# Adaptive-norm hybrid block: differential attention and retention heads, gated output projection

A Trainium2 kernel in Tile, and a series of changes to it. Each change is traced through the code, then its result is given.

The kernel loads `x` and `ctx`, takes RMS statistics, keeps the activations by k-tile in `raws`, and turns each k-tile into high and low `F32R` halves in `hs` once its modulation is known. The modulation of the first `K1` k-tiles is summed by `Ada` on the tensor engine while `SUnit`s sum the key and value columns of the heads in `sheads`; `Ada2` accumulates the rest on the vector engine while `first_parts` sums further partial projections, which pass through `p_dram`. `rests` then completes each head over its remaining k-tiles, with attention or retention and the gate accumulation as background steps, and an output projection follows. The tiles `raws`, `hs`, `acc`, `ring`, `graw` and `gacc` share the 39 slots of tag `a4`, PSUM is split into six `mm` and two `aux` banks, and split weights rotate through three slots each of `raw`, `whi` and `wlo`. Tile derives the semaphores from the tiles' accesses and gives out slots tag by tag.

## The inputs

The reference program's inputs, by name, type and shape:

~~~text
x: float32 [1, 256, 4096]
c: float32 [1, 4096]
ctx: float32 [1, 256, 4096]
c_ctx: float32 [4096]
norm_w: float32 [1, 4096]
ada_w: float32 [1, 4096, 12288]
ada_b: float32 [1, 12288]
w_in: float32 [1, 4096, 14336]
diff_q_norm_w: float32 [1, 128]
diff_k_norm_w: float32 [1, 128]
diff_lambda_q1: float32 [1, 128]
diff_lambda_k1: float32 [1, 128]
diff_lambda_q2: float32 [1, 128]
diff_lambda_k2: float32 [1, 128]
diff_subln_w: float32 [1, 256]
ret_decay_fwd: float32 [1, 8]
ret_decay_bwd: float32 [1, 8]
ret_norm_w: float32 [1, 256]
w_out: float32 [1, 4096, 4096]
~~~

## The kernel

This version passes the check below. Parts that the changes do not touch are left out, as marked.

~~~python
import math
from contextlib import ExitStack, nullcontext
import numpy as np
import concourse.bass as bass
import concourse.tile as tile
from concourse import mybir
from concourse._compat import with_exitstack
F32 = mybir.dt.float32
F32R = mybir.dt.float32r
AF = mybir.ActivationFunctionType
ALU = mybir.AluOpType
AX = mybir.AxisListType
PSUM = bass.MemoryType.PSUM
DRAM = bass.MemoryType.DRAM
P = 128
D = 4096
KT = D // P
L = 256
LC = 256
HA = 8
HB = 8
DK = 128
DV = 256
O_DQ, O_DK, O_DV, O_DG = 0, 2048, 4096, 6144
O_RQ, O_RK, O_RV, O_RG = 8192, 9216, 10240, 12288
EPS = 1e-6
LAM_INIT = 0.8 - 0.6 * math.exp(-0.3 * 0)
QK_SCALE = DK ** -0.5
C_ID, C_SEL, C_J, C_COS, C_SIN, C_END = 0, 128, 130, 514, 770, 1026
CHUNKS = [1, 1] + [2] * 4
K1 = sum(CHUNKS)
LATER = [2, 4, 4, 4, 4, 4]
FILL = 0.9
T_COL = 0.457e-3
T_STEP = {2: 1.49, 4: 2.55}
LEAD = 0.3
NS = 8
ADAB = 6
RAWB = 3
SLOTS = 39
def const_table():
    t = np.zeros((P, C_END), np.float32)
    t[:, C_ID:C_ID + P] = np.eye(P, dtype=np.float32)
    t[:, C_J:C_J + 384] = np.arange(-128, 256, dtype=np.float32)[None, :] - np.arange(P, dtype=np.float32)[:, None]
    n = np.arange(L)
    row = (n // 64).astype(np.float32)
    col = (n % 64).astype(np.float32)
    inv = (np.float32(10000.0) ** (-np.arange(0, 64, 2, dtype=np.float32) / np.float32(64))).astype(np.float32)
    ar = row[:, None] * inv
# ... lines 50 to 58 left out
    for v in range(2):
        for r in range(4):
            t[32 * r + v, C_SEL + v] = 1.0
    return t
@with_exitstack
def hybrid_kernel(es, tc, x, c, ctx, c_ctx, norm_w, ada_w, ada_b, w_in, q_norm_w, k_norm_w,
# ... lines 65 to 72 left out
    cpool = es.enter_context(tc.tile_pool(name="consts", bufs=1, side="left"))
    wpool = es.enter_context(tc.tile_pool(name="w", bufs=2, side="left"))
    a4 = es.enter_context(tc.tile_pool(name="a4", bufs=SLOTS, side="right"))
    mmp = es.enter_context(tc.tile_pool(name="mm", bufs=6, space=PSUM))
    aux = es.enter_context(tc.tile_pool(name="aux", bufs=2, space=PSUM))
    dram = es.enter_context(tc.tile_pool(name="dram", bufs=1, space=DRAM))
    o_dram = dram.tile([HA, P, 2, L], F32, name="o_dram")
    g_dram = dram.tile([1, D], F32, name="g_dram")
    p_dram = {}
    for k in "AB":
        for h in range(8):
            for i in range(3):
                p_dram[f"{k}{h}", i] = dram.tile([P, 2, 512 if k == "A" else 384], F32, name=f"p_dram{k}{h}_{i}")
    def aux_tile(shape, name):
        return aux.tile(shape, F32, name=name, tag="aux")
    def mm_tile(name):
        return mmp.tile([P, 512], F32, name=name, tag="mm")
    tab = cpool.tile([P, C_J], F32, name="tab")
# ... lines 91 to 93 left out
    cT = cpool.tile([P, 2, KT], F32, name="cT")
    modbias = cpool.tile([P, KT, 4], F32, name="modbias")
    nwT = cpool.tile([P, KT], F32, name="nwT")
    ones = cpool.tile([P, P], F32, name="ones")
    nc.vector.memset(ones, 1.0)
    onesr = cpool.tile([P, 32], F32R, name="onesr")
    nc.scalar.copy(onesr, ones[:, 0:32])
    mhalf = cpool.tile([P, 16], F32, name="mhalf")
    nc.vector.memset(mhalf, -0.5)
    neg_lam = cpool.tile([P, 1], F32, name="neg_lam")
    lg = cpool.tile([P, 2, HB], F32, name="lg")
    lg256 = cpool.tile([P, 2, HB], F32, name="lg256")
    def transpose(out_ap, in_ap):
        nc.tensor.transpose(out_ap, in_ap, ident[:in_ap.shape[0], :in_ap.shape[0]])
    raws = [None] * (KT // 2)
    hs = [None] * KT
    def h_hi(kt, a, b):
        return hs[kt][:, 0, a:b]
    def h_lo(kt, a, b):
        return hs[kt][:, 1, a:b]
    def load_x(src, i):
        xt = a4.tile([P, 2, 512], F32, name=f"x{i}", tag="a4")
        nc.sync.dma_start(xt, src[:, i * 512:(i + 1) * 512].rearrange("(r p) n -> p r n", p=P))
        return xt
    NX = D // 512
    xts = [load_x(x, i) for i in range(NX)] + [load_x(ctx, i) for i in range(NX)]
    ada_cm = tc.tile_pool(name="ada", bufs=1, side="left")
    adap = ada_cm.__enter__()
    cpad = adap.tile([P, 2 * KT + 32], F32, name="cpad")
    class Carve:
        def __init__(self, t):
            self.t, self.o = t, 0
        def tile(self, shape, dtype, name=None):
            n = int(np.prod(shape[1:]))
            a = self.t[0:shape[0], self.o:self.o + n]
            self.o += n
            if len(shape) == 3:
                a = a.rearrange("p (a b) -> p a b", a=shape[1])
            return a if dtype == F32 else a.bitcast(dtype)
    if True:
        sp = Carve(wpool.tile([P, 512], F32, name="setup0", tag="wlo", bufs=3))
        cr = sp.tile([64, P], F32, name="cr")
        nc.scalar.dma_start(cr[0:32], c[0].rearrange("(k p) -> k p", p=P))
        nc.scalar.dma_start(cr[32:64], c_ctx.rearrange("(k p) -> k p", p=P))
        st = sp.tile([P, P], F32, name="st")
        nc.scalar.dma_start(st[0:96], ada_b[0].rearrange("(k p) -> k p", p=P))
        nc.scalar.dma_start(st[96:128], norm_w[0].rearrange("(k p) -> k p", p=P))
        ce = sp.tile([64, P], F32, name="ce")
# ... lines 142 to 163 left out
    def ada_load(c0, cn, k0, name):
        n, m = cn * P, 4 // cn
        t = adap.tile([P, m, 2, n], F32, name=name, tag="adaw", bufs=ADAB)
        for s in range(2):
            nc.sync.dma_start(t[:, :, s], ada_w[k0 * P:(k0 + m) * P, s * D + c0 * P:s * D + c0 * P + n]
                              .rearrange("(k p) n -> p k n", p=P))
        return [t[:, k].rearrange("p s n -> p (s n)") for k in range(m)]
    class Ada:
        def __init__(self):
            self.pos = 0
            self.pa = None
            self.loaded = []
        def load(self):
            p = self.pos + len(self.loaded)
            if p >= len(ada_units):
                return
            j, u0, nk = ada_units[p]
            tiles = []
            for k0 in range(u0, u0 + nk, 4 // CHUNKS[j]):
                tiles += ada_load(c0s[j], CHUNKS[j], k0, f"ada{j}_{k0}")
            self.loaded.append(tiles)
        def unit(self):
            j, u0, nk = ada_units[self.pos]
            n = CHUNKS[j] * P
            if not self.loaded:
                self.load()
            tiles = self.loaded.pop(0)
# ... lines 191 to 194 left out
            for i, k in enumerate(range(nk - 1, -1, -1)):
                g, kt = k % 4, u0 + k
                with nullcontext() if prev is None else tc.issue_after(prev):
                    m = nc.tensor.matmul(self.pa[32 * g:32 * (g + 1), :], cpad[:, 2 * kt:2 * kt + 32], tiles[k],
                                         start=(u0 == 0 and i < 4), stop=(u0 + nk == KT and i >= nk - 4),
                                         tile_position=None)
                prev = m.ins if hasattr(m, "ins") else m
# ... lines 202 to 204 left out
        def finish(self, j):
            cn = CHUNKS[j]
            n = cn * P
            ms = adap.tile([P, 2 * n], F32, name=f"ms{j}", tag="hm")
            nc.scalar.copy(ms, self.pa)
            pm = aux_tile([P, cn, 4], f"pm{j}")
            for k in range(cn):
                for s in range(2):
                    nc.tensor.matmul(pm[:, k, 2 * s:2 * s + 2], ms[:, s * n + k * P:s * n + (k + 1) * P], sel,
                                     start=True, stop=True)
            modulate(c0s[j], cn, pm)
    def modulate(k0, cn, pm):
        md = adap.tile([P, cn, 4], F32, name=f"md{k0}", tag="md")
        nc.vector.tensor_tensor(md, pm, modbias[:, k0:k0 + cn, :], op=ALU.add)
        nc.vector.tensor_tensor(md[:, :, 2:4], md[:, :, 2:4],
                                nwT[:, k0:k0 + cn].unsqueeze(2).broadcast_to([P, cn, 2]), op=ALU.mult)
        for k in range(cn):
            kt = k0 + k
            raw = raws[kt // 2][:, kt % 2]
            t = adap.tile([P, 512], F32, name=f"hm{kt}", tag="hm")
            for s in range(2):
                a, b = s * 256, (s + 1) * 256
                nc.vector.scalar_tensor_tensor(t[:, a:b], raw[:, a:b], md[:, k, 2 + s:3 + s], rbc[:, a:b],
                                               op0=ALU.mult, op1=ALU.mult)
            hs[kt] = a4.tile([P, 2, 512], F32R, name=f"h{kt}", tag="a4")
            for s in range(2):
                a, b = s * 256, (s + 1) * 256
                sh = md[:, k, s:s + 1]
                nc.scalar.activation(h_hi(kt, a, b), t[:, a:b], AF.Identity, bias=sh)
                nc.vector.scalar_tensor_tensor(h_lo(kt, a, b), t[:, a:b], sh, h_hi(kt, a, b).bitcast(F32),
                                               op0=ALU.add, op1=ALU.subtract)
    class Ada2:
        def __init__(self):
            self.work = []
            c0 = K1
            for cn in LATER:
                self.work += [(c0, cn, k) for k in range(0, KT, 4 // cn)]
                c0 += cn
            self.ahead = []
            self.avail = K1
            self.credit = 0.0
            self.it = self.steps()
            self.cost = 0.0
            self.done = False
        def load(self):
            if len(self.ahead) < len(self.work):
                c0, cn, k = self.work[len(self.ahead)]
                self.ahead.append(ada_load(c0, cn, k, f"ada2_{c0}_{k}"))
        def steps(self):
            for _ in range(ADAB - 1):
                self.load()
            for i, (c0, cn, k0) in enumerate(self.work):
                n = cn * P
                if k0 == 0:
                    acc = [a4.tile([P, 2 * n], F32, name=f"acc{c0}_{v}", tag="a4") for v in range(2)]
                for k, w in enumerate(self.ahead[i]):
                    for v in range(2):
                        cv = cT[:, v, k0 + k:k0 + k + 1]
                        if k0 + k == 0:
                            nc.vector.tensor_scalar(acc[v], w, cv, None, op0=ALU.mult)
                        else:
                            nc.vector.scalar_tensor_tensor(acc[v], w, cv, acc[v], op0=ALU.mult, op1=ALU.add)
                    yield T_STEP[cn]
                self.load()
                if i + 1 == len(self.work) or self.work[i + 1][0] != c0:
                    pm = aux_tile([P, cn, 4], f"pm2_{c0}")
                    for q in range(cn):
                        for s in range(2):
                            for v in range(2):
                                nc.tensor.matmul(pm[:, q, 2 * s + v:2 * s + v + 1],
                                                 acc[v][:, s * n + q * P:s * n + (q + 1) * P], ones[:, 0:1],
                                                 start=True, stop=True)
                    modulate(c0, cn, pm)
                    self.avail = c0 + cn
                    yield cn * 2.0 + 1.0
        def spend(self, us):
            self.credit += us
            while self.credit > 0 and not self.done:
                try:
                    self.credit -= next(self.it)
                except StopIteration:
                    self.done = True
    ada = Ada()
    rbc = adap.tile([P, 512], F32, name="rbc")
    pr = aux_tile([P, 512], "pr")
    for half in range(2):
        ss = adap.tile([P, 2, NX], F32, name=f"ss{half}", tag="ss")
        for i in range(NX):
            xt = xts[half * NX + i]
            for r in range(2):
                junk = wpool.tile([P, 512], F32, name=f"junk{half}_{i}_{r}", tag="raw", bufs=RAWB)
                nc.scalar.activation(junk, xt[:, r], AF.Square, accum_out=ss[:, r, i:i + 1])
            for q in range(2):
                g = 2 * i + q
                if half == 0:
                    raws[g] = a4.tile([P, 2, 512], F32, name=f"xr{g}", tag="a4")
# ... lines 301 to 306 left out
        rs = adap.tile([P, 2], F32, name=f"rs{half}", tag="rs", bufs=2)
        nc.vector.reduce_sum(rs, ss, axis=AX.X)
        nc.vector.tensor_scalar(rs, rs, 1.0 / D, EPS, op0=ALU.mult, op1=ALU.add)
        nc.gpsimd.tensor_tensor(rs, rs, mhalf[:, 0:2], op=ALU.pow)
        for r in range(2):
            rt = 2 * half + r
            dg = adap.tile([P, P], F32, name=f"dg{rt}", tag="hm")
            nc.vector.tensor_scalar(dg, ident, rs[:, r:r + 1], None, op0=ALU.mult)
            nc.tensor.matmul(pr[:, rt * P:(rt + 1) * P], ones, dg, start=True, stop=True)
        ada.load()
    ada.load()
    nc.scalar.copy(rbc, pr)
    def prep(w_ap, segs, kt0, nk, name):
        ncol = sum(s[1] for s in segs)
        raw = wpool.tile([P, nk, ncol], F32, name="raw" + name, tag="raw", bufs=RAWB)
        o = 0
        for off, wd in segs:
            nc.sync.dma_start(raw[:, :, o:o + wd],
                              w_ap[kt0 * P:(kt0 + nk) * P, off:off + wd].rearrange("(k p) n -> p k n", p=P))
            o += wd
        hi = wpool.tile([P, nk, ncol], F32R, name="whi" + name, tag="whi", bufs=3)
        lo = wpool.tile([P, nk, ncol], F32R, name="wlo" + name, tag="wlo", bufs=3)
        nc.scalar.copy(hi, raw)
        nc.vector.tensor_tensor(lo, raw, hi.bitcast(F32), op=ALU.subtract)
        return [(hi[:, k], lo[:, k]) for k in range(nk)]
    def mm_unit(ps, ncol, xhi, xlo, w, nk, first, last, mid):
        for k in range(nk):
            hi, lo = w[k]
            if k > 0 and mid is not None:
                mid()
            for r, pt in enumerate(ps):
                a, b = xhi(k, r), xlo(k, r)
                f = first and k == 0
                e = last and k == nk - 1
                nc.tensor.matmul(pt[:, :ncol], a, hi, start=f, stop=False)
                nc.tensor.matmul(pt[:, :ncol], a, lo, start=False, stop=False)
                nc.tensor.matmul(pt[:, :ncol], b, hi, start=False, stop=e)
    def a_segs(h):
        return ([(O_DK + 256 * h, 256), (O_DV + 256 * h, 256)], [(O_DQ + 256 * h, 256), (O_DG + 256 * h, 256)])
    def b_segs(h):
        return ([(O_RK + 128 * h, 128), (O_RV + 256 * h, 256)], [(O_RQ + 128 * h, 128), (O_RG + 256 * h, 256)])
    class Unit:
        def __init__(self, segs, kt0, nk, ps_get, name, first, last, nrt, w_ap=None, xs=None, after=None, before=None):
            self.__dict__.update(locals())
            self.w = None
        def prepare(self):
            if self.w is None:
                self.w = prep(w_in if self.w_ap is None else self.w_ap, self.segs, self.kt0, self.nk, self.name)
        def run(self, mid=None):
            self.prepare()
            if self.before is not None:
                self.before()
            ncol = sum(s[1] for s in self.segs)
# ... lines 360 to 365 left out
            mm_unit(self.ps_get(), ncol, xhi, xlo, self.w, self.nk, self.first, self.last, mid)
            if self.after is not None:
                self.after()
    def run_units(units):
        it = iter(units)
        nxt = next(it, None)
        if nxt is not None:
            nxt[0].prepare()
        while nxt is not None:
            (u, post), nxt = nxt, next(it, None)
            if nxt is not None:
                nxt[0].prepare()
            u.run()
            post()
    class Bank:
        def __init__(self, name, n):
            self.name, self.n, self.t = name, n, None
        def __call__(self):
            if self.t is None:
                self.t = [mm_tile(f"{self.name}_{i}") for i in range(self.n)]
            return self.t
    evict_flip = [0]
    def evict(dst, src):
        evict_flip[0] ^= 1
        if evict_flip[0]:
            nc.scalar.copy(dst, src)
        else:
            nc.vector.tensor_copy(dst, src)
    ring, turn = [], [0]
    def new_ring(name, n):
        ring[:] = [a4.tile([P, 1024], F32, name=f"{name}{i}", tag="a4") for i in range(n)]
    class Head:
        def __init__(self, kind, h):
            self.kind, self.h = kind, h
            self.ncol = 512 if kind == "A" else 384
            self.name = f"{kind}{h}"
            self.t = [None, None, None]
        def dst(self, rt, qg):
            i = 2 if qg else rt // 2
            if self.t[i] is None:
                if ring:
                    turn[0] = (turn[0] + 1) % len(ring)
                    self.t[i] = ring[turn[0]][:, 0:2 * self.ncol].rearrange("p (r n) -> p r n", r=2)
                else:
                    self.t[i] = a4.tile([P, 2, self.ncol], F32, name=f"kvqg{self.name}_{i}", tag="a4")
            return self.t[i][:, rt % 2, :]
    def head_units(hd, qg, ktseq, part=False, rest=False, tag=""):
        segs = a_segs(hd.h) if hd.kind == "A" else b_segs(hd.h)
# ... lines 414 to 416 left out
        def before():
            load_part(hd, qg)
        def after():
            for rt in range(nrt):
                d = hd.dst(rt, qg)
                if rest:
                    nc.vector.tensor_tensor(d, bank.t[rt][:, :hd.ncol], d, op=ALU.add)
                elif part:
                    nc.scalar.copy(d, bank.t[rt][:, :hd.ncol])
                else:
                    evict(d, bank.t[rt][:, :hd.ncol])
            if part:
                store_part(hd, qg)
        for i, (kt0, nk) in enumerate(ktseq):
            last = i == len(ktseq) - 1
            units.append(Unit(segs[qg], kt0, nk, bank, f"{hd.name}{tag}_{qg}_{kt0}", i == 0, last, nrt,
                              after=after if last else None,
                              before=before if rest and i == max(0, len(ktseq) - 4) else None))
        return units
    def load_part(hd, qg):
        for i in (2,) if qg else (0, 1):
            hd.dst(2 * i, qg)
            nc.sync.dma_start(hd.t[i], p_dram[hd.name, i])
    def store_part(hd, qg=0):
        for i in (2,) if qg else (0, 1):
            nc.scalar.dma_start(p_dram[hd.name, i], hd.t[i])
            hd.t[i] = None
    def pairs(a, b):
        r = []
        while a < b:
            n = min(2, b - a)
            r.append((a, n))
            a += n
        return r
    sheads = [Head("A", h) for h in range(NS)]
    pbank = [mm_tile(f"psP{r}") for r in range(4)]
    rot = [0]
    class SUnit:
        def __init__(self, hd, kt0, nk):
            self.hd, self.kt0, self.nk = hd, kt0, nk
            self.w = None
        def prepare(self):
            if self.w is None:
                self.w = prep(w_in, a_segs(self.hd.h)[0], self.kt0, self.nk, f"{self.hd.name}s{self.kt0}")
        def run(self, mid):
            self.prepare()
            hd, kt0, nk = self.hd, self.kt0, self.nk
            keep = hd is sheads[-1]
            for r in range(4):
                if r == 2:
# ... lines 467 to 469 left out
                else:
                    rot[0] = (rot[0] + 1) % 3
                    nm = f"ps{hd.name}s{kt0}_{r}"
                    pt = aux_tile([P, 512], nm) if rot[0] == 0 else mm_tile(nm)
                for k in range(nk):
                    kt = kt0 + k
                    hi, lo = self.w[k]
                    a, b = h_hi(kt, r * P, (r + 1) * P), h_lo(kt, r * P, (r + 1) * P)
                    f = k == 0 if not keep else kt == 0
                    e = k == nk - 1 if not keep else kt == K1 - 1
                    nc.tensor.matmul(pt, a, hi, start=f, stop=False)
                    nc.tensor.matmul(pt, a, lo, start=False, stop=False)
                    nc.tensor.matmul(pt, b, hi, start=False, stop=e)
                if not keep:
                    d = hd.dst(r, 0)
                    if kt0 == 0:
                        evict(d, pt)
                    else:
                        nc.vector.tensor_tensor(d, pt, d, op=ALU.add)
    per_chunk = []
    for j, cn in enumerate(CHUNKS):
        per_chunk.append([SUnit(hd, kt0, nk) for kt0, nk in pairs(c0s[j], c0s[j] + cn) for hd in sheads])
    def ada_to(f):
        j = min(int(f), len(CHUNKS))
        a = ada_end[j - 1] if j > 0 else 0
        if j < len(CHUNKS):
            a += int((f - j) * (ada_end[j] - a))
        while ada.pos < a:
            ada.unit()
    ada2 = Ada2()
    allu = [(j, i, len(us), u) for j, us in enumerate(per_chunk) for i, u in enumerate(us)]
    for idx, (j, i, n, u) in enumerate(allu):
# ... lines 502 to 506 left out
        if ada.pos == len(ada_units):
            ada2.spend(0.3)
    heads = {f"A{h}": hd for h, hd in enumerate(sheads)}
    for h in range(NS, HA):
        heads[f"A{h}"] = Head("A", h)
    for h in range(HB):
        heads[f"B{h}"] = Head("B", h)
    for hd in sheads[:-1]:
        store_part(hd)
    for r in range(4):
        nc.scalar.copy(sheads[-1].dst(r, 0), pbank[r])
    store_part(sheads[-1])
    kdone = {(nm, qg): K1 if nm[0] == "A" and not qg else 0 for nm in heads for qg in range(2)}
    def first_parts():
        items = [(f"B{h}", 0) for h in range(HB)] + [(f"A{h}", 1) for h in range(HA)] + [(f"B{h}", 1) for h in range(HB)]
        for nm, qg in items + [(f"A{h}", 0) for h in range(HA)]:
            hd = heads[nm]
            a, b = kdone[nm, qg], ada2.avail
            if a < b and not (a > 0 and ada2.done):
                kdone[nm, qg] = b
                nrt = 2 if qg else 4
                spare = FILL * 2 * 3 * nrt * hd.ncol * T_COL - (0.2 + 2 * hd.ncol * 1.05e-3)
                for u in head_units(hd, qg, pairs(a, b), part=True, rest=a > 0, tag=f"p{a}"):
                    yield u, lambda spare=spare: ada2.spend(spare)
    new_ring("ring", 4)
    run_units(first_parts())
    while not ada2.done:
        ada2.spend(1.0)
    ada_cm.__exit__(None, None, None)
    c2_cm = tc.tile_pool(name="consts2", bufs=1, side="left")
    c2 = c2_cm.__enter__()
    tab2 = c2.tile([P, C_END - C_J], F32, name="tab2")
    J = tab2[:, 0:384]
    cosp = tab2[:, C_COS - C_J:C_COS - C_J + 256].rearrange("p (r d) -> p r d", r=2)
    sinp = tab2[:, C_SIN - C_J:C_SIN - C_J + 256].rearrange("p (r d) -> p r d", r=2)
    subln = c2.tile([P, DV], F32, name="subln")
    retnw = c2.tile([P, DV], F32, name="retnw")
# ... lines 544 to 548 left out
    sp = Carve(wpool.tile([P, 512], F32, name="setup2", tag="raw", bufs=RAWB))
    dec = sp.tile([P, 2, HB], F32, name="dec")
    nc.scalar.dma_start(dec[:, 0], dec_f[0].partition_broadcast(P))
    nc.scalar.dma_start(dec[:, 1], dec_b[0].partition_broadcast(P))
    dflat = dec.rearrange("p a h -> p (a h)")
    n16 = 2 * HB
    two = sp.tile([P, n16], F32, name="two")
    nc.vector.memset(two, 2.0)
    e = sp.tile([P, n16], F32, name="e")
    nc.vector.tensor_scalar(e, dflat, -1.0, None, op0=ALU.mult)
    nc.gpsimd.tensor_tensor(e, two, e, op=ALU.pow)
    z = sp.tile([P, n16], F32, name="z")
    nc.vector.tensor_scalar(z, e, -1.0, 2.0, op0=ALU.mult, op1=ALU.add)
    nc.vector.reciprocal(z, z)
    nc.vector.tensor_tensor(z, z, e, op=ALU.mult)
    z2 = sp.tile([P, n16], F32, name="z2")
    nc.vector.tensor_tensor(z2, z, z, op=ALU.mult)
    acc = sp.tile([P, n16], F32, name="acc")
    nc.vector.memset(acc, 1.0 / 19.0)
    for k in range(17, 0, -2):
        nc.vector.tensor_tensor(acc, acc, z2, op=ALU.mult)
        nc.vector.tensor_scalar(acc, acc, 1.0 / k, None, op0=ALU.add)
    nc.vector.tensor_tensor(acc, acc, z, op=ALU.mult)
    nc.vector.tensor_scalar(acc, acc, -2.0, None, op0=ALU.mult)
    lnv = sp.tile([P, n16], F32, name="lnv")
    nc.vector.tensor_scalar(lnv, e, -1.0, 1.0, op0=ALU.mult, op1=ALU.add)
    nc.scalar.activation(lnv, lnv, AF.Ln)
    small = sp.tile([P, n16], mybir.dt.uint32, name="small")
    nc.vector.tensor_scalar(small, e, 0.5, None, op0=ALU.is_le)
    lgf = lg.rearrange("p a h -> p (a h)")
    nc.vector.select(lgf, small, acc, lnv)
    nc.vector.tensor_scalar(lg256.rearrange("p a h -> p (a h)"), lgf, 256.0, None, op0=ALU.mult)
    sp = Carve(wpool.tile([P, 1024], F32, name="setup1", tag="raw", bufs=RAWB))
    lv = sp.tile([P, 4, DK], F32, name="lv")
    for i, a in enumerate((lq1, lk1, lq2, lk2)):
        nc.scalar.dma_start(lv[:, i], a[0].partition_broadcast(P))
    ls = sp.tile([P, 2], F32, name="ls")
    lp = sp.tile([P, 2, DK], F32, name="lp")
# ... lines 587 to 589 left out
    nc.scalar.activation(ls, ls, AF.Exp)
    nc.vector.tensor_tensor(neg_lam, ls[:, 1:2], ls[:, 0:1], op=ALU.subtract)
    nc.vector.tensor_scalar(neg_lam, neg_lam, -LAM_INIT, None, op0=ALU.add)
    atA_cm = tc.tile_pool(name="attA", bufs=1, side="left")
    at = atA_cm.__enter__()
    wk_b = at.tile([P, DK], F32, name="wk_b")
    wq_b = at.tile([P, DK], F32, name="wq_b")
    nc.scalar.dma_start(wk_b, k_norm_w[0].partition_broadcast(P))
    nc.scalar.dma_start(wq_b, q_norm_w[0].partition_broadcast(P))
    def rope_maps(t, pool, name):
        d = t[:, :, 0:256]
        t1 = pool.tile([P, 2, 2, DK], F32, name="t1" + name, tag="p1")
# ... lines 602 to 609 left out
        nc.vector.tensor_tensor(d4, d4, cosp.unsqueeze(2).broadcast_to([P, 2, 2, DK]), op=ALU.mult)
        nc.vector.tensor_tensor(d4, d4, t1, op=ALU.add)
    def split(hi, lo, src):
        nc.scalar.copy(hi, src)
        nc.vector.tensor_tensor(lo, src, hi.bitcast(F32), op=ALU.subtract)
    def mm3(out_, a, b, start, stop):
        nc.tensor.matmul(out_, a[:, 0], b[:, 0], start=start, stop=False)
        nc.tensor.matmul(out_, a[:, 0], b[:, 1], start=False, stop=False)
        nc.tensor.matmul(out_, a[:, 1], b[:, 0], start=False, stop=stop)
    def silu_gate(g, pool, name):
        eg = pool.tile([P, DV], F32, name="eg" + name, tag="t0")
        nc.scalar.activation(eg, g, AF.Tanh, scale=0.5)
        nc.vector.scalar_tensor_tensor(g, eg, 1.0, g, op0=ALU.add, op1=ALU.mult)
    def attA(hd):
# ... lines 624 to 626 left out
        ss = at.tile([P, 12], F32, name="ss" + n, tag="ss", bufs=2)
        jk = at.tile([P, DK], F32, name="jk" + n, tag="t0")
# ... lines 629 to 632 left out
        rs = at.tile([P, 12], F32, name="rs" + n, tag="rs", bufs=2)
        nc.vector.tensor_scalar(rs, ss, 1.0 / DK, EPS, op0=ALU.mult, op1=ALU.add)
        nc.gpsimd.tensor_tensor(rs, rs, mhalf[:, 0:12], op=ALU.pow)
        qs = at.tile([P, 4], F32, name="qs" + n, tag="qs", bufs=2)
# ... lines 637 to 650 left out
        stt = [at.tile([P, 8], F32, name=f"st{n}{qt}", tag=f"st{qt}", bufs=2) for qt in range(2)]
        for r in range(2):
            silu_gate(qg[:, r, 256:512], at, f"{n}{r}")
        for m in range(2):
# ... lines 655 to 657 left out
            kT = at.tile([P, 2, 512], F32R, name=f"kT{n}_{m}", tag="f4", bufs=2)
# ... lines 659 to 662 left out
            qT = at.tile([P, 2, L], F32R, name=f"qT{n}_{m}", tag="qT")
# ... lines 664 to 670 left out
            for qt in range(2):
# ... lines 672 to 674 left out
                p_ = at.tile([P, 512], F32, name=f"p{n}{qt}{m}", tag=f"p{m}", bufs=2 - m)
# ... lines 676 to 685 left out
        for half in range(2):
            kv = (kvL, kvC)[half]
            vv = at.tile([P, 2, 2, DV], F32R, name=f"vv{n}{half}", tag="f4", bufs=2)
# ... lines 689 to 695 left out
            aT = at.tile([P, 2, 2, L], F32R, name=f"aT{n}{half}", tag="f4", bufs=2)
# ... lines 697 to 702 left out
        for qt in range(2):
            st = stt[qt]
            tt = at.tile([P, DV], F32, name=f"jk2{n}{qt}", tag="t0")
# ... lines 706 to 715 left out
    def store_o(ob, slot, pool, n, tag):
# ... lines 717 to 720 left out
        if slot < HA:
            oT = pool.tile([P, 2, L], F32, name="oT" + n, tag=tag, bufs=2 if tag == "x2" else 1)
            evict(oT, pt)
            nc.scalar.dma_start(o_dram[slot], oT)
        else:
            o_t[slot] = a4.tile([P, 2, 2, L], F32R, name=f"o{slot}", tag="a4")
            split(o_t[slot][:, 0], o_t[slot][:, 1], pt)
        yield
    def attB(hd, at):
# ... lines 730 to 732 left out
        dt0 = at.tile([P, 384], F32, name="dt0" + n, tag="x2", bufs=2)
        dt1 = at.tile([P, 384], F32, name="dt1" + n, tag="x2", bufs=2)
        dl = at.tile([P, 384], F32, name="dl" + n, tag="dl")
        dc = at.tile([P, 384], F32, name="dc" + n, tag="dc")
        lf, lb = lg[:, 0, h:h + 1], lg[:, 1, h:h + 1]
        nlb = at.tile([P, 1], F32, name="nlb" + n, tag="nlb", bufs=2)
        nc.vector.tensor_scalar(nlb, lb, -1.0, None, op0=ALU.mult)
        nc.vector.tensor_scalar(dt0, J, 0.0, lf, op0=ALU.max, op1=ALU.mult)
        nc.vector.tensor_scalar(dt1, J, 0.0, nlb, op0=ALU.min, op1=ALU.mult)
        nc.vector.tensor_tensor(dt0, dt0, dt1, op=ALU.add)
        nc.scalar.activation(dl, dt0, AF.Exp)
        yield
        nc.scalar.activation(dt1, J, AF.Exp, scale=lf, bias=lg256[:, 0, h:h + 1])
        nc.scalar.activation(dc, J, AF.Exp, scale=nlb, bias=lg256[:, 1, h:h + 1])
        nc.vector.tensor_tensor(dc, dc, dt1, op=ALU.add)
        yield
        for t, nm in ((kvL, "k"), (qg, "q")):
            t1 = at.tile([P, 2, DK], F32, name=f"rt{n}{nm}", tag="x2", bufs=2)
# ... lines 751 to 755 left out
            nc.vector.tensor_tensor(t[:, :, 0:DK], t[:, :, 0:DK], cosp, op=ALU.mult)
            nc.vector.tensor_tensor(t[:, :, 0:DK], t[:, :, 0:DK], t1, op=ALU.add)
            yield
        for r in range(2):
            silu_gate(qg[:, r, DK:DK + DV], at, f"{n}{r}")
        kT = at.tile([P, 2, 512], F32R, name="kT" + n, tag="f4", bufs=3)
        qT = at.tile([P, 2, L], F32R, name="qT" + n, tag="qT")
# ... lines 763 to 772 left out
        for half in range(2):
            dd = (dl, dc)[half]
            pt = aux_tile([P, 2, L], f"S{n}{half}")
            sf = at.tile([P, 2, L], F32, name=f"sf{n}{half}", tag="x2", bufs=2)
# ... lines 777 to 781 left out
            sd = at.tile([P, 2, 2, L], F32R, name=f"sd{n}{half}", tag="f4", bufs=3)
            split(sd[:, 0], sd[:, 1], sf)
            yield
            vv = at.tile([P, 2, 2, DV], F32R, name=f"vv{n}{half}", tag="f4", bufs=3)
# ... lines 786 to 789 left out
            for qt in range(2):
                for i in range(2):
                    mm3(po[:, qt], sd[:, :, i, qt * P:(qt + 1) * P], vv[:, :, i], half == 0 and i == 0 and qt == 0, half == 1 and i == 1 and qt == 1)
        yield
        for qt in range(2):
            st = at.tile([P, 2], F32, name=f"st{n}{qt}", tag="st", bufs=2)
            tt = at.tile([P, DV], F32, name=f"jk2{n}{qt}", tag="t0")
            nc.scalar.activation(tt, po[:, qt], AF.Square, accum_out=st[:, 0:1])
            nc.vector.tensor_scalar(st[:, 0:1], st[:, 0:1], 1.0 / DV, EPS, op0=ALU.mult, op1=ALU.add)
            nc.gpsimd.tensor_tensor(st[:, 1:2], st[:, 0:1], mhalf[:, 0:1], op=ALU.pow)
            nc.vector.scalar_tensor_tensor(tt, po[:, qt], st[:, 1:2], retnw, op0=ALU.mult, op1=ALU.mult)
            g = qg[:, qt, DK:DK + DV]
            nc.vector.tensor_tensor(g, tt, g, op=ALU.mult)
        yield
        yield from store_o(qg[:, :, DK:DK + DV], HA + h, at, n, "x2")
    GW = 1024
    GATE_STEPS = D // GW * (KT + 1)
    def gate_task():
        def load(v):
            cb, kt = divmod(v, KT)
            raw = graw[v % 3]
            nc.sync.dma_start(raw, ada_w[kt * P:(kt + 1) * P, 2 * D + cb * GW:2 * D + (cb + 1) * GW])
            return raw
        n = D // GW * KT
        graw = [a4.tile([P, GW], F32, name=f"graw{i}", tag="a4") for i in range(3)]
        ahead = [load(0), load(1)]
        for v in range(n):
            cb, kt = divmod(v, KT)
            raw = ahead.pop(0)
            if v + 2 < n:
                ahead.append(load(v + 2))
            if kt == 0:
                acc = a4.tile([P, GW], F32, name=f"gacc{cb}", tag="a4")
                nc.vector.tensor_scalar(acc, raw, cT[:, 0, kt:kt + 1], None, op0=ALU.mult)
            else:
                nc.vector.scalar_tensor_tensor(acc, raw, cT[:, 0, kt:kt + 1], acc, op0=ALU.mult, op1=ALU.add)
            yield
            if kt == KT - 1:
                ah = wpool.tile([P, GW], F32R, name=f"gah{cb}", tag="whi", bufs=3)
                al = wpool.tile([P, GW], F32R, name=f"gal{cb}", tag="wlo", bufs=3)
                split(ah, al, acc)
                gb = a4.tile([P, GW], F32, name=f"gb{cb}", tag="a4")
                nc.scalar.dma_start(gb[0:1], ada_b[0:1, 2 * D + cb * GW:2 * D + (cb + 1) * GW])
                for q in range(GW // 512):
                    pg = aux_tile([P, 512], f"pg{cb}_{q}")
                    for i, a in enumerate((ah, al)):
                        nc.tensor.matmul(pg[0:32], onesr, a[:, q * 512:(q + 1) * 512], start=i == 0, stop=i == 1)
                    nc.vector.tensor_tensor(gb[0:1, q * 512:(q + 1) * 512], pg[0:1, :], gb[0:1, q * 512:(q + 1) * 512], op=ALU.add)
                nc.scalar.dma_start(g_dram[0:1, cb * GW:(cb + 1) * GW], gb[0:1])
                yield
    tasks = []
    def bg_step():
        while tasks:
            try:
                next(tasks[0])
                return
            except StopIteration:
                tasks.pop(0)
    def bg_drain():
        while tasks:
            bg_step()
    gate = gate_task()
    new_ring("ring", 9)
    atB = [None]
    gate_due = [0.0, sum(len(pairs(a, KT)) for a in kdone.values()) - 40]
    bg_due = [0.0]
    def between(u):
        bg_due[0] += u.nk * 3 * u.nrt * sum(g[1] for g in u.segs) * T_COL / (2.8 if len(tasks) < 2 else 2.0)
        while bg_due[0] >= 1:
            bg_due[0] -= 1
            bg_step()
        gate_due[0] += GATE_STEPS / gate_due[1]
        while gate_due[0] >= 1:
            gate_due[0] -= 1
            next(gate, None)
    def to_B():
        bg_drain()
        atA_cm.__exit__(None, None, None)
        atB_cm = tc.tile_pool(name="attB", bufs=1, side="left")
        atB[:] = [atB_cm.__enter__(), atB_cm]
    def rests():
        for nm in [f"A{h}" for h in range(HA)] + [f"B{h}" for h in range(HB)]:
            hd = heads[nm]
            us = []
            for qg in range(2):
                a = kdone[nm, qg]
                if a < KT:
                    us += head_units(hd, qg, pairs(a, KT), rest=a > 0)
                else:
                    load_part(hd, qg)
            def attend(u, hd=hd):
                between(u)
                if hd.name == "B0":
                    to_B()
                tasks.append(attA(hd) if hd.kind == "A" else attB(hd, atB[0]))
# ... lines 885 to 890 left out
    def load_o(slot):
        stg = a4.tile([P, 2, L], F32, name=f"ostg{slot}", tag="a4")
        nc.sync.dma_start(stg, o_dram[slot])
        o_t[slot] = a4.tile([P, 2, 2, L], F32R, name=f"o{slot}", tag="a4")
        split(o_t[slot][:, 0], o_t[slot][:, 1], stg)
    NB = D // 512
    final_units = []
    def out_ends(nb, bank):
        t = []
        def start():
            gt = a4.tile([P, 512], F32, name=f"gt{nb}", tag="a4")
            nc.scalar.dma_start(gt, g_dram[0, nb * 512:(nb + 1) * 512].partition_broadcast(P))
            xt = a4.tile([P, 2, 512], F32, name=f"xr{nb}", tag="a4")
            nc.scalar.dma_start(xt, x[:, nb * 512:(nb + 1) * 512].rearrange("(r p) n -> p r n", p=P))
            t.extend((gt, xt))
        def end():
            gt, xt = t
            ot = a4.tile([P, 2, 512], F32, name=f"ot{nb}", tag="a4")
            for r in range(2):
                nc.vector.tensor_tensor(ot[:, r], bank.t[r], gt, op=ALU.mult)
                nc.vector.tensor_tensor(ot[:, r], ot[:, r], xt[:, r], op=ALU.add)
                nc.scalar.dma_start(out[r * P:(r + 1) * P, nb * 512:(nb + 1) * 512], ot[:, r])
        return start, end
    order = list(range(HA, HA + HB - 1)) + list(range(HA)) + [HA + HB - 1]
    for nb in range(NB):
        bank = Bank(f"psO{nb}", 2)
# ... lines 917 to 923 left out
    def between3(i):
        if i < HA:
            load_o(i)
        if i < HA + HB - 1:
            bg_step()
            bg_step()
        if i == HA + HB - 3:
            bg_drain()
# ... lines 932 to 934 left out
_INS = ["x", "c", "ctx", "c_ctx", "norm_w", "ada_w", "ada_b", "w_in", "diff_q_norm_w", "diff_k_norm_w",
        "diff_lambda_q1", "diff_lambda_k1", "diff_lambda_q2", "diff_lambda_k2", "diff_subln_w",
        "ret_decay_fwd", "ret_decay_bwd", "ret_norm_w", "w_out"]
_OUTS = [((1, 256, 4096), "float32")]
def kernel(**inputs):
# ... lines 940 to 944 left out
    for name, a in data:
        arrays[f"in_{name}_dram"] = a
        args.append(nc.dram_tensor(f"in_{name}_dram", a.shape, mybir.dt.from_np(a.dtype), kind="ExternalInput").ap())
    for i, (shape, dtype) in enumerate(_OUTS):
        dt = mybir.dt.from_np(np.dtype(dtype))
        args.append(nc.dram_tensor(f"out_{i}_dram", shape, dt, kind="ExternalOutput").ap())
# ... lines 951 to 955 left out
~~~

## The check

Each version is built for the chip and then run in the instruction-level simulator with its race detector on. The run must end, and the outputs must be finite and agree with the reference within bounds. A version can fail by a data race (a PSUM bank conflict among them), a semaphore race, a deadlock, NaN or inf, wrong values, a read of memory that it has not written, or a refusal by the build. The simulator fills memory that was never written with NaN and refuses most reads of bytes that still belong to an earlier tile. Tile gives a tile its slot at its first write; tiles of one tag take their slots in the order in which the code first writes them, while other ready work may be reordered; a deadlock over slots is found when the kernel is built.

## Change 1, to the kernel above

~~~diff
--- before.py
+++ after.py
@@ -27,14 +27,14 @@
 LAM_INIT = 0.8 - 0.6 * math.exp(-0.3 * 0)
 QK_SCALE = DK ** -0.5
 C_ID, C_SEL, C_J, C_COS, C_SIN, C_END = 0, 128, 130, 514, 770, 1026
-CHUNKS = [1, 1] + [2] * 4
+CHUNKS = [1, 1] + [2] * 7
 K1 = sum(CHUNKS)
-LATER = [2, 4, 4, 4, 4, 4]
-FILL = 0.9
+LATER = [4, 4, 4, 4]
+FILL = 0.8
 T_COL = 0.457e-3
 T_STEP = {2: 1.49, 4: 2.55}
 LEAD = 0.3
-NS = 8
+NS = 7
 ADAB = 6
 RAWB = 3
 SLOTS = 39
@@ -260,10 +260,11 @@
                 for k, w in enumerate(self.ahead[i]):
                     for v in range(2):
                         cv = cT[:, v, k0 + k:k0 + k + 1]
-                        if k0 + k == 0:
-                            nc.vector.tensor_scalar(acc[v], w, cv, None, op0=ALU.mult)
-                        else:
-                            nc.vector.scalar_tensor_tensor(acc[v], w, cv, acc[v], op0=ALU.mult, op1=ALU.add)
+                        with in_turn():
+                            if k0 + k == 0:
+                                nc.vector.tensor_scalar(acc[v], w, cv, None, op0=ALU.mult)
+                            else:
+                                nc.vector.scalar_tensor_tensor(acc[v], w, cv, acc[v], op0=ALU.mult, op1=ALU.add)
                     yield T_STEP[cn]
                 self.load()
                 if i + 1 == len(self.work) or self.work[i + 1][0] != c0:
@@ -316,6 +317,9 @@
         ada.load()
     ada.load()
     nc.scalar.copy(rbc, pr)
+    last_lo = [None]
+    def in_turn():
+        return tc.issue_after(last_lo[0])
     def prep(w_ap, segs, kt0, nk, name):
         ncol = sum(s[1] for s in segs)
         raw = wpool.tile([P, nk, ncol], F32, name="raw" + name, tag="raw", bufs=RAWB)
@@ -327,7 +331,8 @@
         hi = wpool.tile([P, nk, ncol], F32R, name="whi" + name, tag="whi", bufs=3)
         lo = wpool.tile([P, nk, ncol], F32R, name="wlo" + name, tag="wlo", bufs=3)
         nc.scalar.copy(hi, raw)
-        nc.vector.tensor_tensor(lo, raw, hi.bitcast(F32), op=ALU.subtract)
+        m = nc.vector.tensor_tensor(lo, raw, hi.bitcast(F32), op=ALU.subtract)
+        last_lo[0] = m.ins if hasattr(m, "ins") else m
         return [(hi[:, k], lo[:, k]) for k in range(nk)]
     def mm_unit(ps, ncol, xhi, xlo, w, nk, first, last, mid):
         for k in range(nk):
@@ -820,9 +825,11 @@
                 ahead.append(load(v + 2))
             if kt == 0:
                 acc = a4.tile([P, GW], F32, name=f"gacc{cb}", tag="a4")
-                nc.vector.tensor_scalar(acc, raw, cT[:, 0, kt:kt + 1], None, op0=ALU.mult)
+                with in_turn():
+                    nc.vector.tensor_scalar(acc, raw, cT[:, 0, kt:kt + 1], None, op0=ALU.mult)
             else:
-                nc.vector.scalar_tensor_tensor(acc, raw, cT[:, 0, kt:kt + 1], acc, op0=ALU.mult, op1=ALU.add)
+                with in_turn():
+                    nc.vector.scalar_tensor_tensor(acc, raw, cT[:, 0, kt:kt + 1], acc, op0=ALU.mult, op1=ALU.add)
             yield
             if kt == KT - 1:
                 ah = wpool.tile([P, GW], F32R, name=f"gah{cb}", tag="whi", bufs=3)
~~~

The change raises `K1` to 16, shortens `LATER`, lowers `FILL`, sets `NS` to 7, and queues the `Ada2` and gate accumulations behind the latest `lo` subtraction through `in_turn`. Two things are to be checked: whether every head that `kdone` starts at `K1` has had its partial sums written to `p_dram`, and whether `last_lo[0]` holds an instruction whenever `in_turn` is entered.

With `NS = 7`, `sheads` holds `A0` to `A6`, and `A7` is made afterwards by `heads[f"A{h}"] = Head("A", h)`. Only members of `sheads` run as `SUnit`s and are stored by the `store_part` calls that directly follow the `allu` loop. The untouched `kdone` line tests `nm[0] == "A"`, so `("A7", 0)` starts at `K1`, which is 16.

If `Ada2` is still working when `first_parts` comes to `A7`, `a` is 16 and `rest=a > 0` is true. If it has finished, `rests` builds units over `pairs(16, KT)` with the same flag. Either way `before` calls `load_part`, and the first access to `p_dram["A7", 0]` is a load of 128 × 2 × 512 floats that no line has stored. A chip would be harmed too: k-tiles 0 to 15 are never summed for this half.

`prep` sets `last_lo[0]` on every call. `gate_task` is stepped from `between`, after the units of `first_parts`, and `Ada2` first under `if ada.pos == len(ada_units):`. The second place does not decide; the unwritten partial enters `A7`'s sum.

Verdict: it produces NaN or inf.

Result: the version produced NaN or inf.

~~~text
NonfiniteError: p_dramA7_0_95 has 131072 nan elements, 100%
~~~

## Change 2, to the kernel above

~~~diff
--- before.py
+++ after.py
@@ -27,10 +27,10 @@
 LAM_INIT = 0.8 - 0.6 * math.exp(-0.3 * 0)
 QK_SCALE = DK ** -0.5
 C_ID, C_SEL, C_J, C_COS, C_SIN, C_END = 0, 128, 130, 514, 770, 1026
-CHUNKS = [1, 1] + [2] * 4
+CHUNKS = [1, 1] + [2] * 7
 K1 = sum(CHUNKS)
-LATER = [2, 4, 4, 4, 4, 4]
-FILL = 0.9
+LATER = [4, 4, 4, 4]
+FILL = 0.8
 T_COL = 0.457e-3
 T_STEP = {2: 1.49, 4: 2.55}
 LEAD = 0.3
~~~

The change moves six k-tiles from `LATER` into `CHUNKS`, so that `K1` becomes 16, and lowers `FILL` to 0.8, with `NS` left at 8. Two things are to be checked: whether the `a4` tiles live late in the shared phase (`raws`, `hs`, head tiles, `acc`) can all get their slots among `SLOTS` without a circular wait, and whether `CHUNKS` and `LATER` together cover `KT` exactly once.

Late in the shared phase `hs` holds 16 `a4` tiles, `raws` keeps the 8 for k-tiles 16 to 31, and seven heads hold two tiles each, since `A7` sums in `pbank`. That is 38 of 39. `acc` asks for two more, so one `acc` tile has to wait. The remaining `SUnit` work needs no new `a4` tile and reads no `acc`; it proceeds, `store_part(hd)` copies the heads out, and 14 slots come free. The wait ends, with no circle.

Afterwards even 32 `hs`, 2 `acc` and 4 `ring` tiles at once would make 38. All 24 halves listed in `items` start from 0 and reach at least 16, so `h0` to `h15` have no reader left in `rests`.

`CHUNKS` sums to 1 + 1 + 14 = 16, and `keep` closes its group at `kt == K1 - 1`. `Ada2` starts with `c0 = K1` and adds four chunks of 4, ending at 32, which is `KT`; each k-tile has one producer. `FILL` only scales `spare`, and `while not ada2.done:` drains whatever is left.

Verdict: it passes the check.

Result: the version passed the check.

## Change 3, on top of change 2

~~~diff
--- before.py
+++ after.py
@@ -34,7 +34,7 @@
 T_COL = 0.457e-3
 T_STEP = {2: 1.49, 4: 2.55}
 LEAD = 0.3
-NS = 8
+NS = 7
 ADAB = 6
 RAWB = 3
 SLOTS = 39
@@ -516,10 +516,10 @@
     for r in range(4):
         nc.scalar.copy(sheads[-1].dst(r, 0), pbank[r])
     store_part(sheads[-1])
-    kdone = {(nm, qg): K1 if nm[0] == "A" and not qg else 0 for nm in heads for qg in range(2)}
+    kdone = {(nm, qg): K1 if heads[nm] in sheads and not qg else 0 for nm in heads for qg in range(2)}
     def first_parts():
-        items = [(f"B{h}", 0) for h in range(HB)] + [(f"A{h}", 1) for h in range(HA)] + [(f"B{h}", 1) for h in range(HB)]
-        for nm, qg in items + [(f"A{h}", 0) for h in range(HA)]:
+        items = [(f"A{h}", 0) for h in range(NS, HA)] + [(f"B{h}", 0) for h in range(HB)]
+        for nm, qg in items + [(f"A{h}", 0) for h in range(NS)]:
             hd = heads[nm]
             a, b = kdone[nm, qg], ada2.avail
             if a < b and not (a > 0 and ada2.done):
~~~

The change sets `NS` to 7, starts `kdone` at `K1` only for heads in `sheads`, and limits `first_parts` to the `qg` 0 halves, with `A7` among its items. Two things are to be checked: whether each head's `kdone` value matches the k-tiles summed into its `p_dram` partials, and whether `rests` computes the `qg` 1 halves over all of `KT` without loading a partial.

`sheads` is `A0` to `A6`; each has k-tiles 0 to 15 stored, and `kdone` gives them 16. `A7` and the `B` heads start at 0 and are summed from k-tile 0 before `store_part`. Values and partials agree.

Every `qg` 1 entry stays 0, so `rests` passes `pairs(0, KT)` with `rest` false: no load, correct sums. But these units read `h0` to `h31` for every head up to `B7`. Those 32 tiles, three `graw`, `gacc0`, and `A0`'s three `ring` tiles, which later heads reuse, fill all 39 `a4` slots.

`A1`'s `load_part` needs a fourth `ring` tile. Until it is loaded, `A1`'s 4 + 2 banks cannot be emptied and fill `mm`; `A2`'s matmuls wait, and its units keep the three `whi` slots. `gacc0` goes only after `split` into `gah0`, at gate step 33. That takes at least 33 × (256 − 40) / 132 = 54 units, while `A0` and `A1` have at most 48. So `gah0` queues behind `A2`'s waiting `whi` tiles, and the circle closes on that `ring` tile.

Verdict: it deadlocks.

Result: the version deadlocked.

~~~text
DeadlockException: Deadlock detected!
Tile ring4_8339 (needed by I-8822, InstDMACopy from kernel.py::439) is waiting for a slot of tag 'a4' of pool 'a4' (bufs=39); all of that tag's slots are held by gacc0_8456, graw0_8450, graw1_8451, graw2_8452, h0_574, h10_2557, h11_2565, h12_2929, h13_2937, h14_3277, h15_3285, h16_4844, h17_4852, h18_4860, h19_4868, h1_811, h20_6276, h21_6284, h22_6292, h23_6300, h24_7583, h25_7591, h26_7599, h27_7607, h28_8239, h29_8247, h2_1093, h30_8255, h31_8263, h3_1101, h4_1441, h5_1449, h6_1813, h7_1821, h8_2185, h9_2193, ring1_8336, ring2_8337, ring3_8338.
Tile psA2_0_0_9469 (needed by I-9473, InstMatmult from kernel.py::341) is waiting for a slot of tag 'mm' of pool 'mm' (bufs=6); all of that tag's slots are held by psA1_0_0_8824, psA1_0_1_8825, psA1_0_2_8826, psA1_0_3_8827, psA1_1_0_9076, psA1_1_1_9077.
[cut]
~~~

## Change 4, on top of change 2

~~~diff
--- before.py
+++ after.py
@@ -34,7 +34,7 @@
 T_COL = 0.457e-3
 T_STEP = {2: 1.49, 4: 2.55}
 LEAD = 0.3
-NS = 8
+NS = 7
 ADAB = 6
 RAWB = 3
 SLOTS = 39
@@ -316,6 +316,9 @@
         ada.load()
     ada.load()
     nc.scalar.copy(rbc, pr)
+    last_lo = [None]
+    def in_turn():
+        return tc.issue_after(last_lo[0])
     def prep(w_ap, segs, kt0, nk, name):
         ncol = sum(s[1] for s in segs)
         raw = wpool.tile([P, nk, ncol], F32, name="raw" + name, tag="raw", bufs=RAWB)
@@ -516,10 +519,10 @@
     for r in range(4):
         nc.scalar.copy(sheads[-1].dst(r, 0), pbank[r])
     store_part(sheads[-1])
-    kdone = {(nm, qg): K1 if nm[0] == "A" and not qg else 0 for nm in heads for qg in range(2)}
+    kdone = {(nm, qg): K1 if heads[nm] in sheads and not qg else 0 for nm in heads for qg in range(2)}
     def first_parts():
-        items = [(f"B{h}", 0) for h in range(HB)] + [(f"A{h}", 1) for h in range(HA)] + [(f"B{h}", 1) for h in range(HB)]
-        for nm, qg in items + [(f"A{h}", 0) for h in range(HA)]:
+        items = [(f"A{h}", 0) for h in range(NS, HA)] + [(f"B{h}", 0) for h in range(HB)]
+        for nm, qg in items + [(f"A{h}", 0) for h in range(NS)]:
             hd = heads[nm]
             a, b = kdone[nm, qg], ada2.avail
             if a < b and not (a > 0 and ada2.done):
~~~

The change sets `NS` to 7, ties the initial `kdone` to `sheads`, limits `first_parts` to the `qg` 0 halves, and defines `last_lo` and `in_turn`. Two things are to be checked: whether no `issue_after` is entered with `last_lo[0]` still `None`, and whether `A7` gets every k-tile exactly once across `first_parts` and `rests`, with its `p_dram` partial stored before any load.

The diff defines `last_lo` and `in_turn` but adds no `with in_turn()`; the `issue_after` in `Ada.unit` takes `prev`. The `None` is never passed.

`("A7", 0)` starts at 0. `first_parts` sums it from k-tile 0 to `ada2.avail` and stores it; `rests` loads it and adds the remaining k-tiles. Each is counted once, and the store precedes the load.

What decides is `a4`. With `first_parts` cut to `qg` 0, all sixteen `qg` 1 entries are 0, and `rests` reads `h0` to `h31` for every head through `B7`. These 32 tiles, three `graw`, `gacc0` and `A0`'s three `ring` tiles, which later heads reuse, make 39. `A1`'s `load_part` asks for a fourth `ring` tile, the fortieth in all. Meanwhile `A1`'s 4 + 2 banks occupy `mm`, `A2` cannot start a matmul, and its first three `whi` tiles stay held. `gacc0` is released by `split` into `gah0` at gate step 33, after at least 33 × 216 / 132 = 54 units; `A0` and `A1` have at most 48. `gah0` therefore stands behind `A2`'s waiting `whi` tile, and every wait leads back to that `ring` tile.

Verdict: it deadlocks.

Result: the version deadlocked.

~~~text
DeadlockException: Deadlock detected!
Tile ring4_8339 (needed by I-8822, InstDMACopy from kernel.py::442) is waiting for a slot of tag 'a4' of pool 'a4' (bufs=39); all of that tag's slots are held by gacc0_8456, graw0_8450, graw1_8451, graw2_8452, h0_574, h10_2557, h11_2565, h12_2929, h13_2937, h14_3277, h15_3285, h16_4844, h17_4852, h18_4860, h19_4868, h1_811, h20_6276, h21_6284, h22_6292, h23_6300, h24_7583, h25_7591, h26_7599, h27_7607, h28_8239, h29_8247, h2_1093, h30_8255, h31_8263, h3_1101, h4_1441, h5_1449, h6_1813, h7_1821, h8_2185, h9_2193, ring1_8336, ring2_8337, ring3_8338.
Tile psA2_0_0_9469 (needed by I-9473, InstMatmult from kernel.py::344) is waiting for a slot of tag 'mm' of pool 'mm' (bufs=6); all of that tag's slots are held by psA1_0_0_8824, psA1_0_1_8825, psA1_0_2_8826, psA1_0_3_8827, psA1_1_0_9076, psA1_1_1_9077.
[cut]
~~~

## Change 5, to the kernel above

~~~diff
--- before.py
+++ after.py
@@ -516,10 +516,10 @@
     for r in range(4):
         nc.scalar.copy(sheads[-1].dst(r, 0), pbank[r])
     store_part(sheads[-1])
-    kdone = {(nm, qg): K1 if nm[0] == "A" and not qg else 0 for nm in heads for qg in range(2)}
+    kdone = {(nm, qg): K1 if heads[nm] in sheads and not qg else 0 for nm in heads for qg in range(2)}
     def first_parts():
-        items = [(f"B{h}", 0) for h in range(HB)] + [(f"A{h}", 1) for h in range(HA)] + [(f"B{h}", 1) for h in range(HB)]
-        for nm, qg in items + [(f"A{h}", 0) for h in range(HA)]:
+        items = [(f"A{h}", 0) for h in range(NS, HA)] + [(f"B{h}", 0) for h in range(HB)]
+        for nm, qg in items + [(f"A{h}", 0) for h in range(NS)]:
             hd = heads[nm]
             a, b = kdone[nm, qg], ada2.avail
             if a < b and not (a > 0 and ada2.done):
~~~

The change derives the initial `kdone` from membership in `sheads` and drops the `qg` 1 halves from `first_parts`, with `NS` still 8. Two things are to be checked: whether `rests` sums each `qg` 1 half over all of `KT` without reading an unwritten `p_dram` tile, and whether `Ada2` still produces every remaining `hs` tile before `ada_cm` exits, though `first_parts` has fewer units.

For `qg` 1, `kdone` is 0, so `rests` passes `pairs(0, KT)` with `rest=a > 0` false. `before` is `None` and `after` evicts into `dst`; no `p_dram` tile is read, and the sums are complete.

`K1` is 10 and `LATER` adds 22, which makes `KT`. `while not ada2.done:` drains `Ada2` ahead of `ada_cm.__exit__(None, None, None)`, so every `hs` tile is written.

But now every head through `B7` reads `h0` to `h31` in `rests`. These 32 tiles, three `graw`, `gacc0` and the three reused `ring` tiles of `A0` fill the 39 `a4` slots, and `A1`'s `load_part` waits for a fourth. `A1`'s 4 + 2 banks then keep `mm` full, `A2`'s matmuls cannot start, and its units hold all three `whi` slots. Only `split` into `gah0`, at gate step 33, would release `gacc0`. `A0` and `A1` have at most 2 × (11 + 16) = 54 units; step 33 then needs at least 33 × (256 + 22 − 40) / 132 = 59.5, and each unit fewer there lowers this by only a quarter. `gah0` comes behind `A2`'s waiting `whi` tiles, which closes the circle.

Verdict: it deadlocks.

Result: the version deadlocked.

~~~text
DeadlockException: Deadlock detected!
Tile ring4_6059 (needed by I-7067, InstDMACopy from kernel.py::439) is waiting for a slot of tag 'a4' of pool 'a4' (bufs=39); all of that tag's slots are held by gacc0_6174, graw0_6168, graw1_6169, graw2_6170, h0_574, h10_3452, h11_3460, h12_4662, h13_4670, h14_4678, h15_4686, h16_5332, h17_5340, h18_5348, h19_5356, h1_840, h20_5546, h21_5554, h22_5562, h23_5570, h24_5760, h25_5768, h26_5776, h27_5784, h28_5959, h29_5967, h2_1149, h30_5975, h31_5983, h3_1157, h4_1536, h5_1544, h6_1947, h7_1955, h8_2334, h9_2342, ring1_6056, ring2_6057, ring3_6058.
Tile psA2_0_0_7561 (needed by I-7565, InstMatmult from kernel.py::341) is waiting for a slot of tag 'mm' of pool 'mm' (bufs=6); all of that tag's slots are held by psA1_0_0_6730, psA1_0_1_6731, psA1_0_2_6732, psA1_0_3_6733, psA1_1_0_7241, psA1_1_1_7242.
[cut]
~~~
